# A change to a kernel

A Trainium2 kernel in Tile. Each change is traced through the code before it is run; then its result is given, and at the end why.

## The inputs

From the reference program:

~~~python
D_MODEL = 1024
BATCH = 1
SEQ = 256
DEPTH = 2
D_MIX = D_MODEL
CONV_CH = D_MIX // 2
SGU_CH = D_MIX - CONV_CH
CONV_GROUPS = 8
SGU_HEADS = 4
SGU_HEAD_DIM = SGU_CH // SGU_HEADS
CONV_WIDTH = 31
CHUNK = 128
D_IN = 2 * CONV_CH + 2 * SGU_CH
D_FF = 2816
N_EXPERTS = 8
TOP_K = 2
N_DENSE = (DEPTH + 1) // 2
N_MOE = DEPTH // 2
EPS = 1e-6
DEPTH_2 = 1
N_META = 16
BLOCK = 128
PAD = BLOCK - N_META
HEAD_DIM = 64
SB_HEADS = 8
SB_WIDTH = SB_HEADS * HEAD_DIM
SWA_Q_HEADS = 16
SWA_KV_HEADS = 2
SWA_GROUP = SWA_Q_HEADS // SWA_KV_HEADS
SWA_WIDTH = SWA_Q_HEADS * HEAD_DIM
SWA_KV_WIDTH = SWA_KV_HEADS * HEAD_DIM
WINDOW = 128
ROPE_THETA = 10000.0
RMS_EPS = 1e-6
SPLITS = (SB_WIDTH, SB_WIDTH, SB_WIDTH, SWA_WIDTH, SWA_KV_WIDTH, SWA_KV_WIDTH, SB_WIDTH, SWA_WIDTH, D_MODEL, D_MODEL)
IN_COLS = sum(SPLITS)
_drawn_inputs = setup_inputs
def setup_inputs(seed=0):
    out = dict(first_inputs(seed))
    for name, value in second_inputs(seed + 1).items():
        if name != "x":
            out[name + "_2"] = value
    return out
def setup_inputs(seed=0):
    import zlib
    import numpy as np
    out = dict(_drawn_inputs(seed))
    spreads = {}
    factors = {'conv_nb': 3.478,
     'sgu_nb': 3.863,
     'norm_gain_2': 7.977,
     'attn_sinks_2': 8.0,
     'final_norm_gain_2': 2.707}
    for name, (base, spread) in spreads.items():
        noise = np.random.default_rng([zlib.crc32(name.encode()), seed]).standard_normal(out[name].shape)
        drawn = base * np.exp(spread * noise) if base else spread * noise
        out[name] = __import__('jax').numpy.asarray(drawn.astype(out[name].dtype))
    for name, factor in factors.items():
        out[name] = (out[name] * factor).astype(out[name].dtype)
    return out
~~~

## The kernel

This version passes the check below. Parts that the changes do not touch are left out, as marked.

~~~python
from collections import deque
from contextlib import ExitStack
import numpy as np
import concourse.bass as bass
import concourse.tile as tile
from concourse import mybir
F32 = mybir.dt.float32
F32R = mybir.dt.float32r
I32 = mybir.dt.int32
AF = mybir.ActivationFunctionType
ALU = mybir.AluOpType
AX = mybir.AxisListType
PSUM = bass.MemoryType.PSUM
P = 128
D = 1024
S = 256
KD = 8
CW = 31
FF = 2816
NE = 8
NFT = FF // P
NCH = FF // 256
# ... lines 23 to 41 left out
HD = 64
NM = 16
NK = NM + S
# ... lines 45 to 48 left out
def consts_c():
# ... lines 50 to 54 left out
    half = HD // 2
# ... lines 56 to 60 left out
    t2 = np.arange(S - NM, S)[None, :] + NM
# ... lines 62 to 132 left out
class Stream:
# ... lines 134 to 137 left out
        self.raw, self.parts, self.live = {}, {}, []
        self.cut, self.late, self.lent = cut, set(), []
    def add(self, pool, nraw, nhl, late=False):
        raws = [(pool.tile([P, 2048], F32, tag="raw%d" % i, name="raw"),) for i in range(nraw)]
        hls = [[pool.tile([P, 1024], F32R, tag="w%s%d" % (t, i), name="w" + t) for t in ("hi", "lo")]
               for i in range(nhl)]
        self.raw_free.extend(raws)
        self.hl_free.extend(hls)
        if late:
            self.late.update(id(t) for t in raws + hls)
# ... lines 148 to 185 left out
    def split(self, u):
        nc = self.nc
        while self.ns < min(u, 2 * len(self.plan)):
            r, h = divmod(self.ns, 2)
            hl = self.early(r, self.hl_free) or self.slot(self.hl_free, r >= self.cut)
            if hl is None:
                return
            if r >= self.nf:
                self.fetch(1)
            t = self.raw[r]
            src = t[h] if len(t) == 2 else t[0][:, h * 1024:h * 1024 + 1024]
            nc.scalar.activation(hl[0], src, AF.Copy)
            pool = self.plan[r][1]
            (nc.gpsimd if pool is True or pool and pool[h] else nc.vector).tensor_sub(hl[1], src, hl[0].bitcast(F32))
            if h:
                self.raw.pop(r)
                self.raw_free.append(t)
            self.parts[self.ns] = hl
            self.ns += 1
    def ahead(self, n):
        self.split(self.pos + n)
        self.fetch()
    def release(self, n=None):
        n = len(self.live) if n is None else n
        self.hl_free.extend(self.live[:n])
        self.live = self.live[n:]
# ... lines 212 to 222 left out
class K:
    RAW, HL = (2, 5), (4, 2)
    def __init__(self, nc, tc, I, O, stop=None):
        self.nc, self.tc, self.I, self.O, self.stop = nc, tc, I, O, stop
# ... lines 227 to 230 left out
    def t1(self, name, dt=F32):
        return self.sm.tile([P, S], dt, tag="t1", name=name, bufs=10)
    def rstd(self, ssq, n, add=0.0):
# ... lines 234 to 236 left out
        nc.vector.tensor_scalar(v, ssq, add, EPS, op0=ALU.add, op1=ALU.add)
# ... lines 238 to 250 left out
    def square(self, b, n):
        if n == 0:
            self.xn[b] = (self.sm.tile([P, D], F32, tag="xn", name="xn", bufs=2),
                          self.sm.tile([P, 2], F32, tag="ss", name="ss", bufs=2))
        xn, ss = self.xn[b]
        c = slice(n * 512, n * 512 + 512)
        self.nc.scalar.activation(xn[:, c], self.x[:, b, c], AF.Square, scale=1.0 / 32, accum_out=ss[:, n:n + 1])
    def norm_r(self, b):
        ss = self.xn[b][1]
        return self.rstd(ss[:, 0:1], 1, ss[:, 1:2])
    def norm_xn(self, b, grow, r=None):
        nc = self.nc
        xn = self.xn[b][0]
        r = self.norm_r(b) if r is None else r
        for h in range(2):
            c = slice(h * 512, h * 512 + 512)
            g = grow[h] if isinstance(grow, list) else grow[:, c]
            nc.vector.scalar_tensor_tensor(xn[:, c], self.x[:, b, c], r, g, op0=ALU.mult, op1=ALU.mult)
        return xn
    def transpose_split(self, xn, hH, hL, off, tag="tr", then=None):
        nc = self.nc
        for q in range(2):
# ... lines 273 to 275 left out
            pv = p.rearrange("p (k t) -> p k t", k=4)
            dst = (slice(None), slice(q * 4, q * 4 + 4), slice(off, off + P))
            nc.scalar.activation(hH[dst], pv, AF.Copy)
            nc.vector.tensor_sub(hL[dst], pv, hH[dst].bitcast(F32))
            if then:
                then(q)
    def split_small(self, src, hi, lo):
        nc = self.nc
        nc.scalar.activation(hi, src, AF.Copy)
        nc.vector.tensor_sub(lo, src, hi.bitcast(F32))
    def mm3(self, out, lh, rh, start, stop):
        mm = self.nc.tensor.matmul
        (a, b), (c, d) = lh, rh
        mm(out, a, c, start=start, stop=False)
        mm(out, a, d, start=False, stop=False)
        mm(out, b, c, start=False, stop=stop)
# ... lines 292 to 294 left out
    def plan(self):
        I = self.I
# ... lines 297 to 299 left out
        if self.stop != "CX":
            p += mix(0)
            p.append(gu(0))
            for i in range(NCH):
                p.append(gu(2 * i + 1))
                if i + 1 < NCH:
                    p.append(gu(2 * i + 2))
                p.append((I["w_d"][i], False))
            p += mix(1)
        self.plan_a = list(p)
        if self.stop in ("M0", "F0", "A"):
            return p
        if self.stop != "CX":
            N = NE * NCH
            for c in range(N + 1):
                if c < N:
                    p += [(I["w_moe"][c * 3 + q], c + q == 0 and (False, True)) for q in range(2)]
                if c:
                    p.append((I["w_moe"][(c - 1) * 3 + 2], False))
        if self.stop != "B":
            p += [(I["w_c"][i], i == 1 or 17 <= i < 24 or (False, i == 0)) for i in range(35)]
        return p
    def run(self):
        nc, tc = self.nc, self.tc
        with ExitStack() as es:
# ... lines 325 to 327 left out
            self.cs = en(tc.tile_pool(name="cs", bufs=1))
            self.sm = en(tc.tile_pool(name="sm", bufs=1))
            ring = en(tc.tile_pool(name="ring", bufs=1))
            self.ph = en(tc.tile_pool(name="ph", bufs=1, side="right"))
            self.x = self.cs.tile([P, 2, D], F32, tag="x", name="x")
            self.con = self.cs.tile([P, C_BD], F32, tag="con", name="con")
            self.ident = self.con[:, C_ID:C_ID + P]
            self.cp = self.cs.tile([P, 2 * CP_L + 64 + KD], F32, tag="cp", name="cp")
# ... lines 336 to 341 left out
            self.W.add(ring, self.RAW[0], self.HL[0], True)
            nc.sync.dma_start(self.x[:, 0, :], self.I["x"][:, 0, :])
            if self.stop != "CX":
                g0 = self.sm.tile([1, D], F32, tag="row", name="g0", bufs=2)
# ... lines 346 to 351 left out
            if self.stop != "CX":
                with tc.tile_pool(name="ringx", bufs=1) as ringx:
                    self.W.add(ringx, self.RAW[1], self.HL[1])
                    with tc.tile_pool(name="pa", bufs=1) as self.pa:
                        self.phase_a()
                    if self.stop in ("M0", "F0", "A"):
                        return self.dump()
                    with tc.tile_pool(name="pb", bufs=1) as self.pb:
                        self.phase_b()
                    if self.stop == "B":
                        return self.dump()
                    self.W.drop()
            else:
                self.c_loads()
                self.c_g2()
                self.c_meta()
# ... lines 368 to 374 stand in the diff
        for b in range(2):
            self.nc.sync.dma_start(self.O["out"][0, b * P:(b + 1) * P, :], self.x[:, b, :])
    def phase_a(self):
        nc, I = self.nc, self.I
        self.W.fetch(1)
        nc.sync.dma_start(self.cp, I["cp"])
# ... lines 381 to 397 left out
    def warm(self, n, tag="tr"):
        p = self.pt(tag, "warm")
        for _ in range(n):
# ... lines 401 to 403 left out
    def new_h(self):
        return [self.ph.tile([P, KD, S], F32R, tag="hx%d" % i, name="h") for i in (2, 3)]
    def pump(self, n=1000, until=None):
        while n > 0 and (until is None or self.bg[until]):
# ... lines 408 to 410 left out
            for q in act[:n]:
                q.pop(0)()
            n -= len(act[:n])
    def spread(self, g):
        ps = [self.pt("acc", "row") for _ in range(2)]
# ... lines 416 to 419 left out
    def sgu_const(self, l):
        nc, I = self.nc, self.I
# ... lines 422 to 426 left out
        self.wsT.append(w)
        self.sg2.append(sb)
# ... lines 429 to 432 left out
    def router_gain(self):
        r0 = 2 * CP_L
        self.gr = self.cp[:, r0:r0 + KD * NE].rearrange("p (k e) -> p k e", k=KD)
        self.nc.vector.tensor_mul(self.gr, self.gr, self.cp[:, r0 + KD * NE:r0 + KD * NE + KD]
                                  .unsqueeze(2).to_broadcast([P, KD, NE]))
    def sgu_const2(self, l):
# ... lines 439 to 442 left out
        for h in range(4):
            c = l * CP_L + CP_SNB + h
            nc.vector.scalar_tensor_tensor(sb[:, h, :], p[:, h * P:(h + 1) * P], self.cp[:, c:c + 1],
                                           sb[:, h, :], op0=ALU.mult, op1=ALU.add)
    def mixer(self, l, late=None):
        nc, W, pa, cp = self.nc, self.W, self.pa, self.cp
        base = l * CP_L
        self.hH, self.hL = h = self.new_h()
        yH = pa.tile([P, KD, S], F32R, tag="yH", name="yH")
        yL = pa.tile([P, KD, S], F32R, tag="yL", name="yL")
# ... lines 453 to 455 left out
        pv = [self.pt("mm"), None]
        def vproj(b, ks=range(8)):
            for k in ks:
                self.mm3(pv[b], [t[:, k, b * P:(b + 1) * P] for t in h], ws[k], k == 0, k == 7)
        if l == 0:
            W.split(2)
# ... lines 462 to 464 left out
            ws = W.next(4, ahead=0)
            ws += W.next(4, ahead=0, keep=True)
            vproj(0, range(4))
            W.ahead(1)
            self.transpose_split(self.xns[1], *h, P)
            vproj(0, range(4, 8))
            W.ahead(2)
        else:
            self.transpose_split(self.xns[0], *h, 0)
            self.square(1, 1)
            r1 = self.norm_r(1)
            ws = W.next(4, ahead=0)
            self.xns[1] = self.norm_xn(1, self.grow, r1)
            ws += W.next(4, ahead=0, keep=True)
            vproj(0, range(4))
            self.transpose_split(self.xns[1], *h, P)
            W.ahead(1)
            vproj(0, range(4, 8))
            W.ahead(2)
# ... lines 484 to 486 left out
        st = self.sm.tile([P, 2, 4, 6], F32, tag="st", name="st")
        mv = self.sm.tile([P, 2, 4, 2], F32, tag="mv", name="mv")
        nm = self.sm.tile([P, 8], F32, tag="nm", name="nm")
        def vstat(b):
            nc.scalar.activation(v[:, b, :], pv[b], AF.Gelu)
# ... lines 492 to 496 left out
        pc = [self.pt("acc", "pc") for _ in range(4)]
# ... lines 498 to 524 left out
        pv[1] = self.pt("tr")
# ... lines 526 to 557 left out
            self.lend(NE * NCH, self.ph.tile([P, 2048], F32, tag="hx3", name="raw"))
            self.lend(NCH + 2, self.ph.tile([P, 2048], F32, tag="hx2", name="raw"))
# ... lines 560 to 569 left out
        def g_out(hp):
# ... lines 571 to 580 left out
            hi, lo = yH[:, 4 + 2 * hp:6 + 2 * hp, :], yL[:, 4 + 2 * hp:6 + 2 * hp, :]
# ... lines 582 to 601 left out
        wo(0, wb, 6, ns=(0,))
# ... lines 603 to 608 left out
        wo(0, wb, 6, ns=(1,))
# ... lines 610 to 637 left out
        wo(0, wd, 2, ks=(0,))
# ... lines 639 to 642 left out
        wo(1, wc, 0, ns=(0,))
# ... lines 644 to 647 left out
        wo(1, wc, 0, ns=(1,))
        W.release(2)
        W.ahead(2 if l else 1)
        wo(1, wd, 2, ks=(0,))
# ... lines 652 to 665 left out
    def t2(self, name, dt=F32):
        return self.sm.tile([P, 512], dt, tag="t2", name=name, bufs=2)
# ... lines 668 to 679 left out
    def gln1(self, pc, l, j, full=True):
# ... lines 681 to 693 left out
        pc, sq = g
# ... lines 695 to 700 left out
        pc = g[0]
# ... lines 702 to 707 left out
        pc, cs = g
        self.nc.scalar.activation(cs, pc[:, :S], AF.Copy)
        self.nc.vector.tensor_mul(cs, pc[:, S:], cs)
    def gln5b(self, g, l, j, yH):
# ... lines 712 to 714 left out
        pc = g[0][:, S:]
        nc.scalar.activation(pc, cs, AF.Silu, scale=cp[:, g0:g0 + 1], bias=cp[:, b0:b0 + 1])
        nc.scalar.activation(yH[:, j, :], pc, AF.Copy)
    def gln6(self, g, j, yH, yL):
        self.nc.vector.tensor_sub(yL[:, j, :], g[0][:, S:], yH[:, j, :].bitcast(F32))
    def preload(self, func):
        self.nc.scalar.preload_act_table(func)
    def ffn(self):
        nc, W = self.nc, self.W
# ... lines 724 to 728 left out
        r1 = self.norm_r(1)
        w = [W.next(8, ahead=1), None]
        self.xns[1] = self.norm_xn(1, self.grow, r1)
        w[1] = W.next(8, ahead=0, keep=True)
        av = []
        for b in range(2):
            p = self.pt("mm")
            for f in range(2):
                for k in range(8):
                    self.mm3(p[:, f * S:(f + 1) * S], [t[:, k, b * P:(b + 1) * P] for t in h], w[f][k], k == 0, k == 7)
                    if (b, f, k) == (0, 1, 3):
                        self.transpose_split(self.xns[1], *h, P, "acc")
                        W.ahead(2)
            pv = p.rearrange("p (f g c) -> p f g c", f=2, g=2)
            a = self.t1("a")
            v = a.rearrange("p (f c) -> p f c", f=2)
            nc.scalar.activation(v, pv[:, :, 0, :], AF.Silu)
            nc.vector.tensor_mul(v, v, pv[:, :, 1, :])
            av.append(a)
        acc = [[self.pt("acc") for _ in range(2)] for _ in range(2)]
        def gu(f, mid=None):
# ... lines 750 to 755 left out
            s = self.t2("s")[:, :S]
# ... lines 757 to 759 left out
            self.split_small(s, *act[f])
        def down(f, b, w, n):
            c = slice(n * 512, n * 512 + 512)
            self.mm3(acc[b][n], [t[:, b * P:(b + 1) * P] for t in act[f]], [t[:, c] for t in w[f % 2]],
                     f == 0, f == NFT - 1)
        def turn():
            for f in range(2):
                act[f] = (self.t1("aH", F32R), self.t1("aL", F32R))
                p = self.pt("tr")
                for b in range(2):
                    nc.tensor.transpose(p[:, b * P:(b + 1) * P], av[b][:, f * P:(f + 1) * P], self.ident)
                self.split_small(p[:, :S], *act[f])
        gu(2, turn)
# ... lines 773 to 791 left out
        wg = W.next(8, ahead=2, keep=True)
# ... lines 793 to 795 left out
        s = self.t2("s")[:, :S]
# ... lines 797 to 799 left out
        self.split_small(s, *act[f])
        W.hl_free.extend(W.live[2:4])
        del W.live[2:4]
        w2 = W.next(2, ahead=2, keep=True)
# ... lines 804 to 815 left out
    def phase_b(self):
# ... lines 817 to 821 left out
        N = NE * NCH
        act, aT, y = {}, {}, {}
        comb = []
        for c in range(N + 1):
            e, i = divmod(c, NCH)
            if c < N:
                p = self.pt("mm", "gu")
                self.gate_up(p, e, 0)
            if c == 0:
                for q in (2, 3):
                    self.gather(0, q)
                rest()
                self.onehot_t(0)
# ... lines 835 to 841 stand in the diff
            if comb:
                comb.pop(0)()
            if 0 < c <= N:
                e1, i1 = divmod(c - 1, NCH)
# ... lines 846 to 858 stand in the diff
            if c < N and e % 2 == 1 and e + 1 < NE:
                if i == 4:
                    self.onehot(e // 2 + 1)
                elif 5 <= i <= 8:
                    self.gather(e // 2 + 1, i - 5)
                elif i == 9:
# ... lines 865 to 867 left out
            if c == N - 4:
                self.tc.mark_branch_hint_location("most", engines=[getattr(mybir.EngineType, e) for e in ("PE", "DVE", "Activation", "Pool", "SP")])
            if c == N - 3:
                self.overflow()
            if self.stop != "B":
                if c == 60:
                    self.c_loads()
                elif c == 64:
                    self.c_g2()
                elif c == 66:
                    self.c_rows()
                elif c == 68:
# ... lines 880 to 888 stand in the diff
        nc, pb = self.nc, self.pb
        V, A, mm = nc.vector, nc.scalar, nc.tensor.matmul
        lend = self.lend
        lend(NCH, *[pb.tile([P, D], F32, tag="yy", name="raw", bufs=2) for _ in range(2)])
        self.xnH = pb.tile([P, 2, D], F32R, tag="xnH", name="xnH")
        hf = pb.tile([P, KD, S], F32, tag="hx1", name="hf")
        self.xnL = pb.tile([P, 2, D], F32R, tag="xnL", name="xnL")
        sm = lambda n, name: pb.tile([P, n], F32, tag=name, name=name)
        be = lambda t: t.rearrange("p (b e) -> p b e", b=2)
        lg, ps = self.pt("mm", "lg"), self.pt("mm", "pos")[:, 0:16]
        cmp, rk, sel, self.posm = self.t1("cmp")[:, :128], sm(16, "rk"), sm(16, "sel"), sm(16, "posm")
        tri = self.con[:, C_TRI:C_TRI + P]
        half = lambda b: slice(b * NE, (b + 1) * NE)
        def turn(b, engs):
            for q in range(2):
                p = self.pt("acc", "ht")
                for k in range(4):
                    c = (q * 4 + k) * P
                    nc.tensor.transpose(p[:, k * P:(k + 1) * P], self.x[:, b, c:c + P], self.ident)
                d = hf[:, q * 4:q * 4 + 4, b * P:(b + 1) * P]
                pv = p.rearrange("p (k t) -> p k t", k=4)
                if engs[q] is V:
                    V.tensor_copy(d, pv)
                else:
                    A.activation(d, pv, AF.Copy)
        def logits(b):
            for k in range(KD):
                mm(lg[:, half(b)], hf[:, k, b * P:(b + 1) * P], self.gr[:, k, :], start=(k == 0), stop=(k == KD - 1))
        def split_hi(b):
            A.activation(self.xnH[:, b, :], xn[b], AF.Copy)
# ... lines 919 to 921 left out
        turn(0, (A, V))
        turn(1, (A, A))
# ... lines 924 to 929 left out
        lend(60, *[self.sm.tile([P, D], F32, tag="row", name="raw", bufs=2) for _ in range(2)])
# ... lines 931 to 933 left out
        for b in range(2):
            V.tensor_scalar(rk[:, half(b)], lg[:, half(b)], r[b], None, op0=ALU.mult)
# ... lines 936 to 940 left out
        V.tensor_reduce(sel, cmp.rearrange("p (e f) -> p e f", f=NE), axis=AX.X, op=ALU.add)
        V.tensor_scalar(sel, sel, 1.5, None, op0=ALU.is_lt)
        mm(ps, tri, sel, start=True, stop=False)
        mm(ps[:, half(1)], self.ones, sel[:, half(0)], start=False, stop=True)
        self.warm(10, "acc")
        split_lo(1)
        lend(60, *[self.sm.tile([P, D], F32, tag="xn", name="raw", bufs=2) for _ in range(2)])
        V.scalar_tensor_tensor(self.posm, sel, -FAR, ps, op0=ALU.mult, op1=ALU.add)
        self.onehot(0)
        self.W.release()
        self.W.ahead(4)
        def rest():
            ex, m1 = sm(16, "ex"), sm(3, "m1")
# ... lines 954 to 956 left out
            A.activation(ex, ex, AF.Exp)
            self.preload(AF.Silu)
            pc = self.pt("acc", "count")
            mm(pc[:, 0:NE], self.ones, sel[:, half(0)], start=True, stop=False)
            mm(pc[:, 0:NE], self.ones, sel[:, half(1)], start=False, stop=True)
            V.tensor_mul(ex, ex, sel)
            V.tensor_reduce(m1, be(ex), axis=AX.X, op=ALU.add)
            V.reciprocal(m1, m1)
            self.gate = sm(16, "gate")
            V.tensor_mul(be(self.gate), be(ex), m1.unsqueeze(2).to_broadcast([P, 2, NE]))
            V.tensor_reduce(cm, pc[:, 0:NE], axis=AX.X, op=ALU.max)
            self.cnt = pb.tile([P, 1], I32, tag="cnt", name="cnt")
            V.tensor_copy(self.cnt, cm)
        return rest
    def onehot(self, pr):
        oh = self.pb.tile([P, 2, 2, P], F32R, tag="oh", name="oh", bufs=2)
# ... lines 973 to 976 left out
    def onehot_t(self, pr):
        nc = self.nc
        oh = self.pairs[pr][0]
        ohT = self.sm.tile([P, 4, P], F32R, tag="t2", name="ohT", bufs=2)
# ... lines 981 to 985 left out
        nc.scalar.activation(ohT, p.rearrange("p (i t) -> p i t", i=4), AF.Copy)
        self.pairs[pr][1] = ohT
    def new_hx(self, pr):
        return [(self.ph if e % 3 == 2 else self.pb).tile([P, 2, KD, P], F32R, tag="hx%d" % (e % 3), name="hx")
                for e in (2 * pr, 2 * pr + 1)]
    def gather(self, pr, q):
        nc = self.nc
        oh, _, hx = self.pairs[pr]
# ... lines 994 to 1000 left out
        pv = p.rearrange("p (k e s) -> p e k s", k=2, e=2)
        hi, lo = [[hx[j][:, i, 2 * q:2 * q + 2, :] for j in range(2)] for i in range(2)]
        for j in range(2):
            nc.scalar.activation(hi[j], pv[:, j], AF.Copy)
        for j in range(2):
            nc.vector.tensor_sub(lo[j], pv[:, j], hi[j].bitcast(F32))
    def gate_up(self, p, e, half, ahead=4):
        w = self.W.next(4, ahead=ahead)
        hx = self.pairs[e // 2][2][e % 2]
        for k in range(4):
            kk = half * 4 + k
            self.mm3(p, [hx[:, t, kk, :] for t in range(2)], w[k], kk == 0, kk == 7)
# ... lines 1013 to 1017 left out
    def act_t(self, a):
# ... lines 1019 to 1023 left out
        self.split_small(p[:, :S], *r)
# ... lines 1025 to 1029 left out
    def y_split(self, y):
        ys = [self.pb.tile([P, D], F32R, tag="yy", name=t, bufs=2) for t in ("yH", "yL")]
        for n in range(2):
            c = slice(n * 512, n * 512 + 512)
            self.split_small(y[n], ys[0][:, c], ys[1][:, c])
        return ys
    def combine(self, e, b, ys, ns=(0, 1)):
        nc = self.nc
        lhs = self.pairs[e // 2][1][:, 2 * b + e % 2, :]
        for n in ns:
            c = slice(n * 512, n * 512 + 512)
            p = self.pt("acc", "cb")
            nc.tensor.matmul(p, lhs, ys[0][:, c], start=True, stop=False)
            nc.tensor.matmul(p, lhs, ys[1][:, c], start=False, stop=True)
            xs = self.x[:, b, c]
            g = b * NE + e
            nc.vector.scalar_tensor_tensor(xs, p, self.gate[:, g:g + 1], xs, op0=ALU.mult, op1=ALU.add)
    def overflow(self):
        nc, tc, pb = self.nc, self.tc, self.pb
        mm = nc.tensor.matmul
        oh, ohT = [self.t1(n).rearrange("p (b t) -> p b t", b=2) for n in ("ov_oh", "ov_ohT")]
        h = pb.tile([P, KD, P], F32, tag="yy", name="ov_h", bufs=2)
        y = pb.tile([P, D], F32, tag="yy", name="ov_y", bufs=2)
        pm = pb.tile([P, 2], F32, tag="ov_pm", name="ov_pm")
        w = pb.tile([P, 2048], F32, tag="hx0", name="ov_w")
# ... lines 1055 to 1058 left out
        with tc.If(self.most > P, label="most"):
            for e in range(NE):
                nc.vector.memset(y, 0.0)
                for b in range(2):
                    c = b * NE + e
                    nc.vector.tensor_scalar(pm[:, b:b + 1], self.posm[:, c:c + 1], -float(P), None, op0=ALU.add)
# ... lines 1065 to 1068 left out
                for d in range(KD):
# ... lines 1070 to 1074 left out
                with tc.For_i(0, NCH, 1) as i:
# ... lines 1076 to 1088 left out
                    for m in range(2):
                        c = slice(m * 512, m * 512 + 512)
# ... lines 1091 to 1093 left out
                for b in range(2):
                    for m in range(2):
                        c = slice(m * 512, m * 512 + 512)
# ... lines 1097 to 1099 left out
                        nc.vector.scalar_tensor_tensor(xs, p, self.gate[:, g:g + 1], xs, op0=ALU.mult, op1=ALU.add)
    def c_loads(self):
        nc, cs, sm, I = self.nc, self.cs, self.sm, self.I
        mt = self.mt = sm.tile([P, D], F32, tag="xn", name="mt", bufs=2)
# ... lines 1104 to 1107 left out
    def c_row(self, p0):
        t = self.sm.tile([P, D], F32, tag="row", name="row", bufs=2)
        for h in range(2):
            c = slice(h * 512, h * 512 + 512)
            p = self.pt("tr", "row")
            self.nc.tensor.matmul(p, self.ones[p0:p0 + 1, :], self.mt[p0:p0 + 1, c], start=True, stop=True)
            self.nc.scalar.activation(t[:, c], p, AF.Copy)
        return t
    def c_g2(self):
        self.g2 = self.c_row(32)
    def c_meta(self):
        nc, cs, sm = self.nc, self.cs, self.sm
        m = self.meta
        xn = sm.tile([NM, D], F32, tag="xn", name="mx", bufs=2)
        ss = sm.tile([P, 2], F32, tag="ss", name="ms", bufs=2)
        nc.vector.memset(ss, 0.0)
        nc.scalar.activation(xn, m, AF.Square, scale=1.0 / 32, accum_out=ss[0:NM, 0:1])
        r = self.rstd(ss[:, 0:1], 1)[0:NM, :]
        nc.vector.scalar_tensor_tensor(m, m, r, self.g2[0:NM, :], op0=ALU.mult, op1=ALU.mult)
    def c_meta2(self):
        nc, m = self.nc, self.meta
# ... lines 1129 to 1156 stand in the diff
                c = (q * 4 + k) * P
                nc.tensor.transpose(p[:, k * P:(k + 1) * P], u[b][:, c:c + P], self.ident)
            pv = p.rearrange("p (k t) -> p k t", k=4)
# ... lines 1160 to 1204 stand in the diff
        R = pc.tile([1, NK], F32, tag="R", name="R")
        p = self.pt("tr", "rp")
        for b in range(2):
            mm(p[0:1, b * P:(b + 1) * P], self.r2[:, b:b + 1], self.ident, start=True, stop=True)
        V.memset(R[:, 0:NM], 1.0)
        V.tensor_copy(R[:, NM:], p[0:1, 0:S])
        self.cR = R
    def c_column2(self):
        nc, pc = self.nc, self.pc
        V, mm = nc.vector, nc.tensor.matmul
# ... lines 1215 to 1218 left out
        mm(p[0:32, 2:3], R[:, NK - 32:], one, start=True, stop=True)
        mm(p[32:48, 2:3], R[:, NK - NM:], one, start=True, stop=True)
        self.rv = pc.tile([P, 3], F32, tag="rv", name="rv")
        V.tensor_copy(self.rv[:, 0:2], p[:, 0:2])
        V.tensor_copy(self.rv[0:48, 2:3], p[0:48, 2:3])
    def phase_c(self):
        nc, pc, W, I = self.nc, self.pc, self.W, self.I
        V, A, mm = nc.vector, nc.scalar, nc.tensor.matmul
# ... lines 1227 to 1234 stand in the diff
        nc.sync.dma_start(self.cc, I["consts_c"][:, :D_NT2])
        self.sink = pc.tile([P, 16], F32, tag="sink", name="sink")
        src = I["sinks"]
        nc.sync.dma_start(self.sink, bass.AP(tensor=src.tensor, offset=src.offset, ap=[[0, P], [1, 16]]))
        hx = [t[:, :, NM:] for t in hT]
        ws = []
        pv = [self.pt("acc", "pv") for _ in range(3)]
        def v_part(t, ks):
            h = [[u[:, k, t * P:t * P + P] for u in hU] for k in range(KD)]
            for k in ks:
                for j in range(2):
# ... lines 1246 to 1265 stand in the diff
                c = (q * 4 + k) * P
                nc.tensor.transpose(p[:, k * P:(k + 1) * P], self.c_u[b][:, c:c + P], self.ident)
# ... lines 1268 to 1280 stand in the diff
        v01 = self.sm.tile([P, 2, 512], F32, tag="xn", name="v01", bufs=2)
        k3 = self.sm.tile([P, 3, NK], F32R, tag="xn", name="k3", bufs=2)
        ks = [[k3[:, 0, :], k3[:, 1, :]], [k3[:, 2, :], pc.tile([P, NK], F32R, tag="k4", name="k4")]]
        self.rep16 = self.t1("rep16")[0:48, 0:P]
        for r in (slice(0, 32), slice(32, 48)):
            nc.vector.tensor_copy(self.rep16[r].rearrange("p (h c) -> p h c", h=8),
                                  self.ident[r, r.stop - NM:r.stop].unsqueeze(1).to_broadcast([r.stop - r.start, 8, NM]))
        vl = self.t2("vl")
        def v_out():
            self.c_column2()
            rv = self.rv
# ... lines 1292 to 1301 stand in the diff
            self.proj(p[:, :n], w, h, 8, 0, P)
            return p
        self.iR = pc.tile([P, P], F32R, tag="iR", name="iR")
        A.activation(self.iR, self.ident, AF.Copy)
        self.nR = pc.tile([P, 816], F32R, tag="nR", name="nR")
        nc.gpsimd.tensor_copy(self.nR, neg[:, :816])
        self.triR = pc.tile([P, P], F32R, tag="triR", name="triR")
        A.activation(self.triR, neg[:, 816:944], AF.Copy)
        oneR = pc.tile([P, 1], F32R, tag="oneR", name="oneR")
        A.activation(oneR, self.ones[:, 0:1], AF.Copy)
        self.oneR = oneR.to_broadcast([P, P])
        for j in range(4):
            p = proj1(hT, NK)
            a, b = 2 * j, 2 * j + 1
            A.activation(kz[0:64, a, :], p[0:64, 0:S], AF.Copy)
            V.tensor_copy(kz[64:P, b, :], p[64:P, 0:S])
            V.tensor_copy(kp[0:64, j, a * NM:(a + 1) * NM], p[0:64, S:NK])
            V.tensor_copy(kp[64:P, j, b * NM:(b + 1) * NM], p[64:P, S:NK])
            if j == 0:
                v_out()
        q = pc.tile([P, 4, S], F32, tag="o4", name="q", bufs=4)
# ... lines 1323 to 1328 stand in the diff
        o = [pc.tile([P, 4, S], F32, tag="o4", name="o", bufs=4) for _ in range(3)]
        gs = [self.ph.tile([P, KD, S], F32, tag="hx2", name="gs")]
        gs += [self.sm.tile([P, 4, S], F32, tag="row", name="gw", bufs=2) for _ in range(2)]
        part = lambda g: slice(64 * g, 64 * g + 64)
        def f_k(j):
            p = proj1(hT, NK)
            turn = self.rope(p, NK, 0, 1.0)
            def rest():
                kr = turn()
                def place():
                    for g in range(2):
                        A.activation(ks[g][0][part(g)], kr[part(g)], AF.Copy)
                    for g in range(2):
                        r, o = part(g), part(1 - g)
                        hi, lo = ks[g]
                        nc.gpsimd.tensor_sub(lo[r], kr[r], hi[r].bitcast(F32))
                        for t in ks[g]:
# ... lines 1346 to 1348 left out
        def f_v(j):
            p = proj1(hT, NK)
            A.activation(vsT, p[:, :NK], AF.Copy)
            self.sw_rep(vsT)
        def f_q(j):
            p = proj1(hx, S)
            turn = self.rope(p, S, NM, 0.125)
            def rest():
                qr = turn()
                def place():
                    for g in range(2):
                        r, o = part(g), part(1 - g)
                        t = qs[j // 4][:, j % 4, g, :]
                        A.activation(t[r], qr[r], AF.Copy)
# ... lines 1363 to 1365 left out
        def f_c(dst):
            p = proj1(hx, S)
            A.activation(dst, p[:, :S], AF.Copy)
# ... lines 1369 to 1375 left out
        def F():
            late.append(next(fill)())
            later = [f() for f in late[:-1] if f]
            late[:-1] = [f for f in later if callable(f)]
        self.sb_setup1(kp, q, v01, vl)
        self.sb1(0, kz, q)
        F()
        self.sb_setup2()
        self.sb1(1, kz, q)
        F()
        for i in range(8):
            self.sb2(i)
            if i == 7:
                self.sw1(0, qs, ks)
# ... lines 1390 to 1392 left out
            if i < 6:
                self.sb1(i + 2, kz, q)
# ... lines 1395 to 1398 left out
        def silu(i):
            A.activation(z[i], z[i], AF.Silu)
        def oz(i):
            os.append([pc.tile([P, 4, S], F32R, tag="z4", name="oH", bufs=3),
                       pc.tile([P, 4, S], F32R, tag="o4", name="oL", bufs=4)])
            self.split_small(o[i], *os[i])
        def sigm(dp):
            gb = gs[0][:, 2 * dp:2 * dp + 2, :]
            gw = gs[1 + dp // 2][:, 2 * (dp % 2):2 * (dp % 2) + 2, :]
            for g in (gb, gw):
                A.activation(g, g, AF.Sigmoid)
            return gb, gw
        pt0 = pc.tile([P, 2, 8, P], F32, tag="m8", name="pt0", bufs=2)
        self.sw["pt0"] = pt0
        for j in range(8):
# ... lines 1414 to 1419 left out
            if j < 7:
                self.sw1(j + 1, qs, ks)
# ... lines 1422 to 1441 left out
        mH, mL = [pool.tile([P, KD, S], F32R, tag=t, name="mg", bufs=n) for pool, t, n in ((pc, "m8", 2), (self.ph, "hx3", 1))]
        acc = [[self.pt("acc") for _ in range(2)] for _ in range(2)]
        def wo(w, k, ns=(0, 1), bs=(0, 1)):
            for b in bs:
                for n in ns:
# ... lines 1447 to 1476 left out
        half = [slice(h * 512, h * 512 + 512) for h in range(2)]
# ... lines 1478 to 1481 left out
        def root(b):
            ss = self.xn[b][1]
# ... lines 1484 to 1486 left out
        def scale(b, h, rs):
# ... lines 1488 to 1497 left out
        r1 = root(1)
# ... lines 1499 to 1503 left out
        nc, pc, cc = self.nc, self.pc, self.cc
        mm = nc.tensor.matmul
# ... lines 1506 to 1526 left out
        return self.pc.tile([P, 400], F32, tag="lb", name=name, bufs=6)
# ... lines 1528 to 1530 left out
        nc.scalar.activation(l, l, AF.Exp, scale=-1.0)
# ... lines 1532 to 1534 left out
    def sb1(self, h, kz, q):
        nc = self.nc
        mm = nc.tensor.matmul
# ... lines 1538 to 1544 left out
        hl = [self.pc.tile([P, 400], F32R, tag=t, name=t, bufs=2) for t in ("sH", "sL")]
# ... lines 1546 to 1550 left out
        mm = nc.tensor.matmul
# ... lines 1552 to 1564 left out
        mm = nc.tensor.matmul
# ... lines 1566 to 1575 left out
    def rope(self, p, n, pos0, scale):
# ... lines 1577 to 1580 left out
        def turn():
            cos, sin = cc[:, D_COS + pos0:D_COS + pos0 + n], cc[:, D_SIN + pos0:D_SIN + pos0 + n]
            for d in range(4):
                a, b = slice(32 * d, 32 * d + 32), slice(32 * (d ^ 1), 32 * (d ^ 1) + 32)
                nc.gpsimd.tensor_mul(rt[a, :n], qt[b, :n], sin[b])
            nc.gpsimd.tensor_mul(qt[:, :n], qt[:, :n], cos)
            nc.gpsimd.tensor_add(qt[:, :n], qt[:, :n], rt[:, :n])
            return qt[:, :n]
# ... lines 1589 to 1594 left out
        nc, pc, cc = self.nc, self.pc, self.cc
# ... lines 1596 to 1610 left out
        nc, pc = self.nc, self.pc
        mm = nc.tensor.matmul
# ... lines 1613 to 1652 left out
        mm = nc.tensor.matmul
# ... lines 1654 to 1666 left out
        mm = nc.tensor.matmul
# ... lines 1668 to 1688 left out
        mm = nc.tensor.matmul
# ... lines 1690 to 1698 left out
def kernel(**inputs):
# ... lines 1700 to 1703 left out
    I = {k: nc.dram_tensor(k, v.shape, mybir.dt.from_np(v.dtype), kind="ExternalInput").ap() for k, v in arrays.items()}
# ... lines 1705 to 1709 left out
~~~

## The check

Each version is built for the chip and then run in the instruction-level simulator with its race detector on. The run must end, and the outputs must be finite and agree with the reference within bounds. A version can fail by a data race, a semaphore race, a deadlock, NaN or inf, wrong values, a read of memory that it has not written, or a refusal by the build. The simulator fills memory that was never written with NaN and refuses most reads of bytes that still belong to an earlier tile. Tile gives a tile its slot at its first write; tiles of one tag take their slots in the order in which the code first writes them, while other ready work may be reordered; a deadlock over slots is found when the kernel is built.

## Change 1, to the kernel above

~~~diff
--- before.py
+++ after.py
@@ -368,7 +368,8 @@
                 self.c_rows()
                 self.c_meta2()
                 with tc.tile_pool(name="pj", bufs=1) as pj:
-                    self.c_enter([lambda ns: 0] * 2)
+                    self.c_ready()
+                    self.c_enter(0, None)
             with tc.tile_pool(name="pc", bufs=1) as self.pc:
                 self.phase_c()
     def dump(self):
@@ -835,7 +836,7 @@
             if 0 < c < N:
                 aT[c - 1] = self.act_t(act.pop(c - 1))
             if c < N:
-                self.gate_up(p, e, 1, 2 if c == N - 1 else 4)
+                self.gate_up(p, e, 1)
                 act[c] = self.silu_mul(p)
             if c == N - 1 and self.stop != "B":
                 nc.scalar.preload_act_table_set("natural_log_exp_and_others")
@@ -846,13 +847,16 @@
                 if i1 == 0:
                     y[e1] = [self.pt("acc", "y") for _ in range(2)]
                 w = self.W.next(2, ahead=4 if c < N - 1 else 2)
-                if c == N and self.stop != "B":
-                    self.c_ready()
                 for n in range(2):
                     self.down(y[e1], aT[c - 1], i1, w, n)
                     if c == N - 1 and n == 0:
                         aT[c] = self.act_t(act.pop(c))
-                        self.W.ahead(4)
+                        if self.stop != "B":
+                            self.c_ready()
+                            self.W.ahead(4)
+                if c == N and self.stop != "B":
+                    self.c_enter(e1, y.pop(e1))
+                    return
                 if i1 == NCH - 1:
                     ys = self.y_split(y.pop(e1))
                     comb = [lambda b=b, e1=e1, ys=ys, **kw: self.combine(e1, b, ys, **kw) for b in range(2)]
@@ -880,9 +884,6 @@
                     self.c_meta()
                 elif c == 70:
                     self.c_meta2()
-        if self.stop != "B":
-            self.c_enter(comb)
-            return
         for f in comb:
             f()
     def routing(self):
@@ -1129,28 +1130,34 @@
         p = self.pt("tr", "mp")
         for k in range(KD):
             nc.tensor.transpose(p[:, k * NM:(k + 1) * NM], m[:, k * P:(k + 1) * P], self.ident[0:NM, 0:NM])
-        self.hT = [self.ph.tile([P, KD, NK], F32R, tag="hx2", name="hT")]
-        p = p[:, 0:P].rearrange("p (k t) -> p k t", k=KD)
-        h = self.hT[0]
-        self.split_small(p, h[:, :, 0:NM], h[:, :, NM:2 * NM])
+        self.hT = [self.ph.tile([P, KD, NK], F32R, tag="hx%d" % i, name="hT") for i in (2, 3)]
+        self.split_small(p[:, 0:P].rearrange("p (k t) -> p k t", k=KD), *[t[:, :, 0:NM] for t in self.hT])
         nc.vector.tensor_mul(self.g2, self.g2, self.gf)
     def c_rows(self):
         self.gf = self.c_row(64)
     def c_ready(self):
-        nc = self.nc
-        self.hT.append(self.ph.tile([P, KD, NK], F32R, tag="hx3", name="hT"))
-        nc.vector.tensor_copy(self.hT[1][:, :, 0:NM], self.hT[0][:, :, NM:2 * NM].bitcast(F32))
         self.gg = [self.pt("mm", "gg") for _ in range(2)]
         for n in range(2):
-            nc.scalar.activation(self.gg[n], self.g2[:, n * 512:n * 512 + 512], AF.Copy)
-    def c_enter(self, before):
+            self.nc.vector.tensor_copy(self.gg[n], self.g2[:, n * 512:n * 512 + 512])
+    def c_enter(self, e, y):
         nc, sm = self.nc, self.sm
         V, A = nc.vector, nc.scalar
         u = [sm.tile([P, D], F32, tag="xn", name="xn", bufs=2) for _ in range(2)]
         half = [slice(h * 512, h * 512 + 512) for h in range(2)]
+        ss = self.css = sm.tile([P, 4, 2], F32, tag="ss4", name="ss4", bufs=2)
+        junk = self.t2("junk")
+        if y:
+            ys = [self.pb.tile([P, D], F32R, tag="yy", name=t, bufs=2) for t in ("yH", "yL")]
+        def split(n):
+            if y:
+                self.split_small(y[n], *[t[:, half[n]] for t in ys])
         def add(b, n):
-            before[b](ns=(n,))
+            if y:
+                self.combine(e, b, ys, (n,))
             V.tensor_mul(u[b][:, half[n]], self.x[:, b, half[n]], self.gg[n])
+        def power(b, n, x=None):
+            A.activation(junk, self.x[:, b, half[n]] if x is None else x, AF.Square, scale=1.0 / 32,
+                         accum_out=ss[:, n + (0 if x is None else 2), b:b + 1])
         def turn(b, q):
             p = self.pt("tr")
             for k in range(4):
@@ -1160,45 +1167,33 @@
             dst = (slice(None), slice(q * 4, q * 4 + 4), slice(NM + b * P, NM + (b + 1) * P))
             A.activation(self.hT[0][dst], pv, AF.Copy)
             return lambda: V.tensor_sub(self.hT[1][dst], pv, self.hT[0][dst].bitcast(F32))
+        split(0)
+        add(0, 0)
+        split(1)
         self.W.release()
+        self.W.ahead(3)
+        add(1, 0)
+        power(0, 0)
+        lo = turn(0, 0)
+        lo()
+        add(0, 1)
+        add(1, 1)
         self.W.ahead(4)
-        ss = self.css = sm.tile([P, 4, 2], F32, tag="ss4", name="ss4", bufs=2)
-        junk = self.t2("junk")
-        def power(b, n):
-            A.activation(junk, self.x[:, b, half[n]], AF.Square, scale=1.0 / 32, accum_out=ss[:, n, b:b + 1])
-        add(0, 0)
-        add(0, 1)
-        turn(0, 0)()
-        power(0, 0)
-        add(1, 0)
-        turn(0, 1)()
-        power(0, 1)
-        add(1, 1)
-        self.c_turn, self.c_u = turn, u
+        self.c_turn, self.c_u, self.c_power = turn, u, power
     def c_factor(self):
-        nc, sm, pc = self.nc, self.sm, self.pc
-        V, A, mm = nc.vector, nc.scalar, nc.tensor.matmul
+        nc, sm = self.nc, self.sm
+        V = nc.vector
         ss = self.css
         v = sm.tile([P, 2, 2], F32, tag="nv", name="nv", bufs=2)
         r = sm.tile([P, 2, 2], F32, tag="nr", name="nr", bufs=2)
-        self.r1 = r[:, 0, :]
-        junk = pc.tile([P, 512], F32, tag="kp", name="junk")
-        for b in range(2):
-            t = pc.tile([P, 4 * S], F32, tag="z4", name="y", bufs=3)
-            for n in range(2):
-                c = slice(n * 512, n * 512 + 512)
-                V.tensor_mul(t[:, c], self.x[:, b, c], self.gf[:, c])
-                if b:
-                    A.activation(junk, self.x[:, b, c], AF.Square, scale=1.0 / 32, accum_out=ss[:, n, b:b + 1])
-                A.activation(junk, t[:, c], AF.Square, scale=1.0 / 32, accum_out=ss[:, 2 + n, b:b + 1])
+        self.r1, self.r2 = r[:, 0, :], r[:, 1, :]
         V.scalar_tensor_tensor(v[:, 0, :], ss[:, 0, :], EPS, ss[:, 1, :], op0=ALU.add, op1=ALU.add)
         V.scalar_tensor_tensor(v[:, 1, :], v[:, 0, :], EPS, ss[:, 2, :], op0=ALU.mult, op1=ALU.add)
         V.tensor_add(v[:, 1, :], v[:, 1, :], ss[:, 3, :])
         nc.gpsimd.tensor_tensor(r.rearrange("p a b -> p (a b)"), v.rearrange("p a b -> p (a b)"),
                                 self.mhalf[:, 0:1].to_broadcast([P, 4]), op=ALU.pow)
-        self.r2 = r[:, 1, :]
         for b in range(2):
-            A.activation(self.c_u[b], self.c_u[b], AF.Copy, scale=r[:, 1, b:b + 1])
+            nc.scalar.activation(self.c_u[b], self.c_u[b], AF.Copy, scale=r[:, 1, b:b + 1])
     def c_column(self):
         nc, pc = self.nc, self.pc
         V, mm = nc.vector, nc.tensor.matmul
@@ -1227,8 +1222,6 @@
         hU = self.hT
         hT = [pc.tile([P, KD, NK], F32R, tag="hT%d" % i, name="hT") for i in range(2)]
         hl = self.t2("hl", F32R)[:, :KD * 48].rearrange("p (k t) -> p k t", k=KD)
-        kz = pc.tile([P, 8, S], F32, tag="m8", name="kz", bufs=2)
-        nc.gpsimd.memset(kz, 0.0)
         self.cc = pc.tile([P, D_NT2], F32, tag="cc", name="cc")
         neg = pc.tile([P, 4 * S], F32, tag="z4", name="neg", bufs=3)
         nc.sync.dma_start(neg[:, :944], I["consts_c"][:, D_NT2:])
@@ -1246,20 +1239,53 @@
                     mm(pv[t], h[k][0], ws[k][j], start=(k + j == 0), stop=False)
             for k in ks:
                 mm(pv[t], h[k][1], ws[k][0], start=False, stop=(k == 7))
+        def v_last(ks):
+            for k in ks:
+                for j in range(2):
+                    mm(pv[2][0:48, :], hl[:, k, :], ws[k][j], start=(k + j == 0), stop=(k + j == 8))
+        def hl_part(q):
+            k = slice(4 * q, 4 * q + 4)
+            nc.gpsimd.tensor_copy(hl[:, k, 0:32], hU[0][:, k, NK - 32:])
+            nc.gpsimd.tensor_copy(hl[:, k, 32:48], hU[1][:, k, NK - NM:])
+        y = [pc.tile([P, 4 * S], F32, tag="z4", name="y", bufs=3) for _ in range(2)]
+        def gain(b, n):
+            c = slice(n * 512, n * 512 + 512)
+            nc.gpsimd.tensor_mul(y[b][:, c], self.x[:, b, c], self.gf[:, c])
+        def power(b, n):
+            self.c_power(b, n, y[b][:, n * 512:n * 512 + 512])
         for i in range(4):
             ws += W.next(2, 1, 3 - i, True)
+        gain(0, 0)
         v_part(0, range(4))
-        lo = [self.c_turn(1, 0), self.c_turn(1, 1)]
+        lo = self.c_turn(1, 0)
+        lo()
+        gain(1, 0)
+        self.c_power(1, 0)
+        power(0, 0)
+        hl_part(0)
+        v_part(1, range(4))
+        lo = self.c_turn(0, 1)
+        gain(0, 1)
+        lo2 = self.c_turn(1, 1)
+        lo()
+        lo2()
+        gain(1, 1)
+        power(1, 0)
+        for b in range(2):
+            self.c_power(b, 1)
+        for b in range(2):
+            power(b, 1)
+        hl_part(1)
+        v_last(range(4))
+        W.release(2)
         v_part(0, range(4, 8))
-        for f in lo:
-            f()
-        nc.gpsimd.tensor_copy(hl[:, :, 0:32], hU[0][:, :, NK - 32:])
-        nc.gpsimd.tensor_copy(hl[:, :, 32:48], hU[1][:, :, NK - NM:])
-        v_part(1, range(4))
+        self.c_factor()
+        W.ahead(2)
         v_part(1, range(4, 8))
-        self.c_factor()
         for i in range(2):
             A.activation(hT[i][:, :, 0:NM], hU[i][:, :, 0:NM].bitcast(F32), AF.Copy)
+        kz = pc.tile([P, 8, S], F32, tag="m8", name="kz", bufs=2)
+        nc.gpsimd.memset(kz, 0.0)
         def turn(b, q):
             p = self.pt("tr")
             for k in range(4):
@@ -1268,13 +1294,14 @@
             t = p.rearrange("p (k t) -> p k t", k=4)
             dst = (slice(None), slice(q * 4, q * 4 + 4), slice(NM + b * P, NM + (b + 1) * P))
             self.split_small(t, hT[0][dst], hT[1][dst])
-        for i in range(4):
-            for k in (2 * i, 2 * i + 1):
-                for j in range(2):
-                    mm(pv[2][0:48, :], hl[:, k, :], ws[k][j], start=(k + j == 0), stop=(k + j == 8))
-            W.release(1)
-            W.ahead(2)
-            turn(i // 2, i % 2)
+        turn(0, 0)
+        v_last((4, 5))
+        turn(0, 1)
+        v_last((6, 7))
+        W.release()
+        W.ahead(2)
+        turn(1, 0)
+        turn(1, 1)
         self.c_column()
         kp = pc.tile([P, 4, P], F32, tag="kp", name="kp")
         nc.gpsimd.memset(kp, 0.0)
@@ -1292,10 +1319,6 @@
             A.activation(v01[:, 0, :], pv[0], AF.Copy, scale=rv[:, 0:1])
             V.tensor_scalar(v01[:, 1, :], pv[1], rv[:, 1:2], None, op0=ALU.mult)
             V.tensor_scalar(vl[0:48, :], pv[2][0:48, :], rv[0:48, 2:3], None, op0=ALU.mult)
-            for b in range(2):
-                x = self.x[:, b, :]
-                nc.gpsimd.tensor_scalar(x, x, self.r1[:, b:b + 1], None, op0=ALU.mult)
-                nc.gpsimd.tensor_mul(x, x, self.gf)
         def proj1(h, n):
             w = W.next(8, 1, 2)
             p = self.pt("mm", "pj")
@@ -1323,6 +1346,8 @@
         for j in range(4):
             p = proj1(hx, S)
             A.activation(q[:, j, :], p[:, :S], AF.Copy, scale=0.125)
+            if j < 2:
+                A.activation(self.x[:, j, :], y[j], AF.Copy, scale=self.r1[:, j:j + 1])
         qs = [pool.tile([P, 4, 2, S], F32R, tag=t, name="qs", bufs=n) for pool, t, n in ((pc, "m8", 2), (self.ph, "hx3", 1))]
         vsT = pc.tile([P, NK], F32, tag="vsT", name="vsT")
         z = [pc.tile([P, 4, S], F32, tag="z4", name="z", bufs=3) for _ in range(3)]
~~~

### Trace

1. Diff, hunk by hunk.
 - `run`, CX path: `c_ready()` then `c_enter(0, None)`.
 - `phase_b`: the second half of `gate_up` at c = 87 uses ahead 4. `c_ready` moves to c = 87, between the halves of `down`. At c = 88 `c_enter(e1, y.pop(e1))` is called and the function returns.
 - Loop tail: the old `c_enter(comb)` goes.
 - `c_meta2` (c = 70): both `hT` tiles (tags hx2 and hx3 of `ph`) are created and written. `c_ready` loses its hx3 tile and writes `gg` by VectorE.
 - `c_enter`: takes yy tiles, combines halves, keeps junk (t2) and `css`.
 - `c_factor`: loses the y tiles (z4) and the kp junk.
 - `phase_c`: new `gain`, `power`, `hl_part` and `v_last`; kz moves later; y sits in z4; x is written by ScalarE in the q loop.

2. Accumulators of `css`, [P, 4, 2]. Rows 0 and 1 come from x: (0,0) in `c_enter`, then `c_power(1, 0)` and `c_power(b, 1)`. Rows 2 and 3 come from y: `power(0, 0)`, `power(1, 0)` and `power(b, 1)`. All eight columns are written before `self.c_factor()`. Each y half has its `gain` first: (0,0), (1,0), (0,1), (1,1). The algebra of v is untouched. Closed.

3. Matmul groups. `v_last(range(4))` starts at k + j = 0; only k = 7, j = 1 gives 8, in `v_last((6, 7))`. `v_part(0, range(4))` reads columns 0..127 of k 0..3, which come from meta and `turn(0, 0)`. `v_part(1, range(4))` reads columns 128..255, which need b = 0 and b = 1 for q = 0; `c_turn(1, 0)` with its `lo()` precedes it. k 4..7 are read after `lo()` and `lo2()`. `hl_part(0)` reads columns 240..271, all of b = 1, after its turn. Closed.

4. Are the weights released too soon? The old loop did one `release(1)` per two k, so one live pair holds two k. `W.release(2)` frees k 0..3 after `v_part(0, ·)`, `v_part(1, ·)` and `v_last` over 0..3. The later uses are k 4..7. Closed.

5. z4 has 3 slots: neg, y0 and y1. The three z tiles come later, and the last reads of y are the ScalarE copies at j = 0 and 1 of the q loop. Tag row holds g2 and gf; gf is read by `gain`, and the `gw` tiles come later. Tag t2 has 2 slots. ohT is last read by the last `combine`, junk is read and written until `power(1, 1)`, and hl takes ohT's slot. vl is first written in `v_out`, after junk and hl end. m8: kz is only later. The removed kp junk leaves tag kp to `kp` alone. Closed.

6. Engines and memories. `gg` is fp32 PSUM written by VectorE, which the Trainium skill's PSUM page allows for 4-byte dtypes. The GpSimd operands in `gain` and `hl_part` are SBUF. `gg` takes two mm banks at c = 87, after `silu_mul(p)`, and no `gate_up` follows. The yy tiles of `c_enter` come after the combines of expert 6 and after `overflow`. Closed.

7. Tag hx3 in `ph` has bufs=1. Who owns it at c = 70? Phase A does `self.lend(NE * NCH, self.ph.tile([P, 2048], F32, tag="hx3", name="raw"))`. The body of `lend` is left out. The unit of its first number shows at the other calls:
 - `lend(NCH, ...)` for yy: the first `y_split` is due at c = 11 (i1 = 10, c − 1 = 10).
 - `lend(60, ...)` for xn and row: `c_loads` takes xn at c = 60 and `c_g2` takes row at c = 64.
 - `lend(NCH + 2, ...)` for hx2: `gather` of pair 1 writes expert 2's hx2 from c = 16.
 So the number is the chunk up to which the tile serves as a raw weight buffer. For hx3 it is 8 · 11 = 88, the end of the expert weights. The old code agrees: hx3 was taken only in `c_ready` at c = 88, after the last `W.next(2)`, and the low part of meta was parked in `h[:, :, NM:2 * NM]` of hx2 until then.

8. After the change, c = 70 runs `self.split_small(..., *[t[:, :, 0:NM] for t in self.hT])`. Its `tensor_sub` is the first write of the hx3 `hT`. The slot belongs to the raw tile, whose release depends on all its accessors, including fetches and splits the code writes after c = 70. Chunks 71..87 still take three rounds each, so this buffer is used several more times.

9. Does that only delay the write, or close a cycle? Work on weights does not read hT[1]. The sub holds one tr bank meanwhile.

10. The code is not straight-line. At c = N − 3 = 85 `overflow()` opens `with tc.If(self.most > P, label="most")`. A Tile `If` is scheduled as a discrete unit that inside instructions cannot leave. If it also bounds the code before it, the blocked sub from c = 70 must be placed before it, and accesses written after it cannot come ahead.

11. Is the raw tile still used after c = 85? The plan then has left: c = 86, three rounds; c = 87, three; c = 88, one: seven rounds. `overflow` follows `W.next(2, ahead=4)`, which splits four half rounds, about two rounds. About five rounds remain unsplit, each sitting in or going into a raw tile. The raws open to expert rounds are about 2 + 5 + the hx3 one = 8, since yy, hx2, row and xn have been withdrawn. With hx3 lent through the last expert round, its last split is among the last eight or so rounds, more likely than not one of the five after the `If`. Then the sub at c = 70 waits for the raw's release, the release waits for a split beyond the `If`, and the `If` waits for the sub. That is a cycle over a slot, found at the build. The exact free-list order is in lines left out, so this last link is likely, not proved.

12. hx2 at c = 70: its last holder is expert 5's hx (5 % 3 = 2), last read at c = 65. Experts 6 and 7 use hx0 and hx1. This tile closes, as in the old code; only hx3 does not.

13. Weighing. The arithmetic, accumulation groups, operand legality and other tags close. The open fault is hT[1] taking the single hx3 slot at c = 70 while `lend(NE * NCH, ...)` keeps it as a weight buffer to c = 88, with the `If` at c = 85 between. Forecast: a slot deadlock when the kernel is built. The remaining doubt is that the raw's last use falls before the `If`.

Verdict before the run: it deadlocks (chance of passing: 22 in 100).

### Result

The version deadlocked.

~~~text
DeadlockException: Deadlock detected!
Tile hT_8631 (needed by I-8633, InstTensorTensor from kernel.py::285) is waiting for a slot of tag 'hx3' of pool 'ph' (bufs=1); all of that tag's slots are held by raw_3376.
If the tiles on a line above must be live at the same time, raise bufs= for their tag or give some of them another tag.
  line 1731, in kernel: with tile.TileContext(nc) as tc:
~~~

## Trying a fix

Steps 7 to 11 found it: raw_3376 is the raw tile lent with NE * NCH, and I-8633 writes hT_8631, the low half in c_meta2. The hx3 claim can return behind the last expert W.next; c_enter serves both callers there.

~~~diff
--- before.py
+++ after.py
@@ -1131,6 +1131,7 @@
         for k in range(KD):
             nc.tensor.transpose(p[:, k * NM:(k + 1) * NM], m[:, k * P:(k + 1) * P], self.ident[0:NM, 0:NM])
-        self.hT = [self.ph.tile([P, KD, NK], F32R, tag="hx%d" % i, name="hT") for i in (2, 3)]
-        self.split_small(p[:, 0:P].rearrange("p (k t) -> p k t", k=KD), *[t[:, :, 0:NM] for t in self.hT])
+        self.hT = [self.ph.tile([P, KD, NK], F32R, tag="hx2", name="hT")]
+        h = self.hT[0]
+        self.split_small(p[:, 0:P].rearrange("p (k t) -> p k t", k=KD), h[:, :, 0:NM], h[:, :, NM:2 * NM])
         nc.vector.tensor_mul(self.g2, self.g2, self.gf)
     def c_rows(self):
@@ -1143,4 +1144,6 @@
         nc, sm = self.nc, self.sm
         V, A = nc.vector, nc.scalar
+        self.hT.append(self.ph.tile([P, KD, NK], F32R, tag="hx3", name="hT"))
+        V.tensor_copy(self.hT[1][:, :, 0:NM], self.hT[0][:, :, NM:2 * NM].bitcast(F32))
         u = [sm.tile([P, D], F32, tag="xn", name="xn", bufs=2) for _ in range(2)]
         half = [slice(h * 512, h * 512 + 512) for h in range(2)]
~~~

At c = 70 only hx2 is claimed. The hx3 write follows the If and the last expert W.next(2), as in the passing kernel. The copy reads columns 16 to 31 before turn(0, 0) overwrites them, and c_enter needs hT[1] no earlier. No tile or space is added. The risk is a second fault hidden by the build stop, such as the order of tags t2, z4 or yy, or the stream's free weight slots, whose code is left out. Chance of passing: 80 in 100.

The patched version passed the check.

The run confirms that the hx3 slot is obtainable at the head of `c_enter`; the patched version was not run on a chip. The patch cures the fault. It gives up one part of the change, filling both `hT` tiles in `c_meta2`, and adds a copy through hx2. `c_ready` at c = 87 is another likely place. That the last expert split is written by then rests on left-out lines of the stream.

## Why change 1 failed

The rule is Tile's: a tile gets its slot at its first write, and the slot comes free only after every access of the tile that held it, those written later in the code included. The message shows the first part of it, a write that waits for a held slot. What keeps the later accesses of the raw tile from overtaking that write is not printed.

Before the change, `c_meta2` parked the low half in hx2, and `c_ready` took hx3 at c = 88, behind the last expert `W.next(2)`. No access of the lent tile was then left to write.

On a chip. The build stops while the instructions are being ordered, so no program exists and nothing reaches a chip.

The trace in hindsight. The forecast was right. Steps 7 and 8 decided it and hold: the lend number 88 against a first write at c = 70. Step 7 reads the unit of that number from the other calls, since the body of `lend` is left out, and step 11 guesses the free-list order. The result settles that the hx3 slot was still held by the raw tile and that the wait never ends. It does not settle what closes the cycle. Step 5 has one slip without effect: `junk` is only written, never read.

To carry over. When a change moves the first write of a tile to an earlier point, find which lent or earlier tile owns the slot it will take. Check that each access of that owner is either written before the new point or can be scheduled without waiting, directly or through other work, for the moved write.
